# A change to a kernel

A Trainium2 kernel in raw Bass. Each change is traced through the code before it is run; then its result is given, and at the end why.

## The inputs

From the reference program:

~~~python
D_MODEL = 2048
BATCH = 1
SEQ = 128
DEPTH = 1
DEC_BATCH = 1
DEC_SEQ = 512
PAST_LEN = 128
GRID_W = 64
NA_HEADS = 8
NA_HEAD_DIM = 64
NA_WIDTH = NA_HEADS * NA_HEAD_DIM
NA_WIN_ROWS = 8
NA_WIN_COLS = 16
SG_GROUPS = 4
SG_GROUP_DIM = 128
SG_WIDTH = SG_GROUPS * SG_GROUP_DIM
SG_CHUNK = 128
RW_HEADS = 16
RW_HEAD_DIM = 64
RW_WIDTH = RW_HEADS * RW_HEAD_DIM
DECAY_LORA = 64
AAA_LORA = 64
GATE_LORA = 128
N_EXPERTS = 16
D_EXPERT = 1024
CAPACITY_FACTOR = 2
N_MOD = 6
NORM_EPS = 1e-6
GN_EPS = 64e-5
IN_COLS = 3 * NA_WIDTH + 2 * SG_WIDTH + 3 * RW_WIDTH + DECAY_LORA + AAA_LORA + GATE_LORA
kernel_name = 'hybrid_diffusion_natten_sgu_rwkv7_ec_step'
_drawn_inputs = setup_inputs
def setup_inputs(seed: int = 0) -> dict:
    key = jax.random.key(seed)
    ks = iter(jax.random.split(key, 40))
    L, D = DEPTH, D_MODEL
    def nrm(shape, scale):
        return scale * jax.random.normal(next(ks), shape, jnp.float32)
    return {
        'x_prompt': nrm((BATCH, SEQ, D), 1.0),
        'x_sample': nrm((DEC_BATCH, DEC_SEQ, D), 1.0),
        'cache_k': nrm((DEC_BATCH, L, PAST_LEN, NA_HEADS, NA_HEAD_DIM), 1.0),
        'cache_v': nrm((DEC_BATCH, L, PAST_LEN, NA_HEADS, NA_HEAD_DIM), 1.0),
        'state_wkv': nrm((DEC_BATCH, L, 2, RW_HEADS, RW_HEAD_DIM, RW_HEAD_DIM), 1.0),
        'c': nrm((DEC_BATCH, D), 1.0),
        'c_ctx': nrm((D,), 1.0),
        'w_ada': nrm((L, D, N_MOD * D), 0.5 * D ** -0.5),
        'b_ada': nrm((L, N_MOD * D), 0.02),
        'g_pre_mix': 1.0 + nrm((L, D), 0.02),
        'g_post_mix': 1.0 + nrm((L, D), 0.02),
        'g_pre_ffn': 1.0 + nrm((L, D), 0.02),
        'g_post_ffn': 1.0 + nrm((L, D), 0.02),
        'w_in': nrm((L, D, IN_COLS), D ** -0.5),
        'na_rpb': nrm((L, NA_HEADS, 2 * NA_WIN_ROWS - 1, 2 * NA_WIN_COLS - 1), 0.1),
        'sg_gain': 1.0 + nrm((L, SG_WIDTH), 0.02),
        'sg_w': nrm((L, SG_GROUPS, SG_CHUNK, SG_CHUNK), SG_CHUNK ** -0.5),
        'sg_b': 1.0 + nrm((L, SG_GROUPS, SG_CHUNK), 0.02),
        'rw_w0': jax.random.uniform(next(ks), (L, 2, RW_WIDTH), jnp.float32, -5.0, 0.0),
        'rw_w2': nrm((L, 2, DECAY_LORA, RW_WIDTH), 0.1 * DECAY_LORA ** -0.5),
        'rw_a0': nrm((L, 2, RW_WIDTH), 0.1),
        'rw_a2': nrm((L, 2, AAA_LORA, RW_WIDTH), 0.5 * AAA_LORA ** -0.5),
        'rw_g2': nrm((L, GATE_LORA, RW_WIDTH), GATE_LORA ** -0.5),
        'rw_kk': 0.85 + nrm((L, RW_WIDTH), 0.02),
        'rw_ka': 1.0 + nrm((L, RW_WIDTH), 0.02),
        'rw_rk': nrm((L, RW_HEADS, RW_HEAD_DIM), 0.1),
        'rw_ln_w': 1.0 + nrm((L, RW_WIDTH), 0.02),
        'rw_ln_b': nrm((L, RW_WIDTH), 0.02),
        'w_out': nrm((L, D, D), D ** -0.5),
        'w_router': nrm((L, D, N_EXPERTS), D ** -0.5),
        'w_gate': nrm((L, N_EXPERTS, D, D_EXPERT), D ** -0.5),
        'w_up': nrm((L, N_EXPERTS, D, D_EXPERT), D ** -0.5),
        'w_down': nrm((L, N_EXPERTS, D_EXPERT, D), D_EXPERT ** -0.5),
    }
def setup_inputs(seed=0):
    import zlib
    import numpy as np
    out = dict(_drawn_inputs(seed))
    spreads = {}
    factors = {'g_post_mix': 2.748,
     'g_post_ffn': 8.0,
     'na_rpb': 4.195,
     'sg_gain': 4.995,
     'sg_b': 3.567,
     'rw_w2': 6.546,
     'rw_kk': 3.505,
     'rw_ln_w': 4.347,
     'rw_ln_b': 8.0}
    for name, (base, spread) in spreads.items():
        noise = np.random.default_rng([zlib.crc32(name.encode()), seed]).standard_normal(out[name].shape)
        drawn = base * np.exp(spread * noise) if base else spread * noise
        out[name] = __import__('jax').numpy.asarray(drawn.astype(out[name].dtype))
    for name, factor in factors.items():
        out[name] = (out[name] * factor).astype(out[name].dtype)
    return out
~~~

## The kernel

This version passes the check below. Parts that the changes do not touch are left out, as marked.

~~~python
from contextlib import ExitStack
import numpy as np
import concourse.bass as bass
from concourse import mybir
F32 = mybir.dt.float32
ALU = mybir.AluOpType
ACT = mybir.ActivationFunctionType
AX_X = mybir.AxisListType.X
P = 128
D = 2048
KD = D // P
TP, TS = 128, 512
T = TP + TS
NT = T // P
GRID_W, NAH, DH = 64, 8, 64
NAW = NAH * DH
SGG = 4
RW = 1024
NPAIR = RW // P
CK = 64
NCK = T // CK
NCP = TP // CK
NE, DE = 16, 1024
CAPS, CAPP = 2 * TS // NE, 2 * TP // NE
NCOL = 3 * NAW + 2 * 512 + 3 * RW + 256
NAW_C = 16
NORM_EPS, GN_EPS = 1e-6, 64e-5
NEG = -1.0e30
W2 = 2 * GRID_W - 1
NR = 2 * (TS // GRID_W) - 1
ZQ, ZK, ZU, ZR, ZKC, ZV, ZX = 0, 4, 8, 12, 20, 28, 36
NZ = 38
class Chain:
    def __init__(self, eng, sem):
        self.eng, self.sem, self.n = eng, sem, 0
    def link(self, ins):
        self.n += 1
        ins.then_inc(self.sem, 1)
        self.eng.wait_ge(self.sem, self.n)
def dram_ap(ap, offset, dims):
# ... lines 41 to 50 stand in the diff
        def sem(name):
            return nc.alloc_semaphore(name)
        cond = sb("ada_cond", [2 * KD, P])
        cond_s = sb("ada_cond_silu", [2 * KD, P])
        ident = sb("ada_ident", [P, P])
        cond_t = sb("ada_cond_t", [P, 2, KD])
# ... lines 57 to 128 stand in the diff
    MR = 4
    WB = 256
    NBLK = NCOL // WB
    KINDS = "zzvzs" + "z" * 7
    H0 = 5
    ZROW = [ZQ, ZK, None, ZU, None]
    with ExitStack() as ctx:
        def sb(name, shape):
            return ctx.enter_context(nc.sbuf_tensor(name, shape, F32))
        def sem(name):
            return nc.alloc_semaphore(name)
        ident = sb("pj_ident", [P, P])
        xt = sb("pj_x", [P, 2, D])
        junk = sb("pj_junk", [P, D])
        ssq = sb("pj_ssq", [P, NT])
        rstd = sb("pj_rstd", [P, NT])
        rr = sb("pj_rr", [P, NT])
        modr = sb("pj_modr", [5 * KD, P])
# ... lines 147 to 149 left out
        ring = sb("pj_ring", [P, 2, KD, WB])
        stage = sb("pj_stage", [P, 4, 768])
        cond = sb("pj_cond", [P, 2 * KD])
# ... lines 153 to 155 left out
        ps = ctx.enter_context(nc.psum_tensor("pj_ps", [P, 8, 512], F32))
# ... lines 157 to 160 left out
        turned, h_act, h_dve = sem("pj_turned"), sem("pj_hact"), sem("pj_hdve")
# ... lines 162 to 183 left out
        def _(sp):
            for t in range(NT):
                if t >= 2:
                    sp.wait_ge(turned, 4 * (t - 1))
                sp.dma_start(xt[:, t % 2, :], x_rows(t)).then_inc(x_in[t % 2], 16)
                if t == 0:
                    sp.dma_start(ident[:], ident_d).then_inc(const_in, 16)
                    for i, (cnd, part) in enumerate(((0, 0), (0, 1), (1, 0), (1, 1))):
                        sp.dma_start(modr[i * KD:(i + 1) * KD, :],
                                     mod_d[cnd, part * D:(part + 1) * D].rearrange("(k p) -> k p", p=P)).then_inc(const_in, 16)
                    sp.dma_start(modr[4 * KD:5 * KD, :], g_pre.rearrange("o (k p) -> (o k) p", p=P)).then_inc(const_in, 16)
                    sp.dma_start(cond[:], cond_d).then_inc(const_in, 16)
                if t == 1:
                    for b in range(2):
                        sp.dma_start(ring[:, b, :, :], w_cols(b)).then_inc(w_got[b], 16)
            def load(h, half, kind):
                sp.wait_ge(col_done, 4 * h + 2 * half - 2)
                sp.dma_start(ring[:, half, :, :], w_cols(2 * h + half)).then_inc(w_got[half], 16)
# ... lines 202 to 209 left out
            sp.wait_ge(turned, 4 * NT)
            sp.wait_ge(col_done, 2 * (NBLK - 1))
            for i in range(4):
                sp.dma_start(m_tiles[i], bcast_rows(b_ada, (2 + i) * D, D, 2)).then_inc(m_bias, 16)
            for i in range(4):
                sp.wait_ge(m_rows, i + 1)
                sp.dma_start(mod_d[:, (2 + i) * D:(3 + i) * D], m_tiles[i]).then_inc(m_out, 16)
# ... lines 217 to 237 left out
        def _(act):
            for t in range(NT):
# ... lines 240 to 243 left out
                for q in (0, 2):
                    act.wait_ge(turned, 4 * t + q + 1)
                    act.wait_ge(mod_ready, 1)
                    for j in range(4):
                        k, cnd = 4 * q + j, min(t, 1)
                        a = nc.scalar.activation(hT[:, k, t * P:(t + 1) * P], ps[:, (4 * t + q) % 4, j * P:(j + 1) * P],
                                                 ACT.Identity, scale=gsc[:, cnd, k:k + 1],
                                                 bias=modt[:, 2 * cnd, k:k + 1])
# ... lines 252 to 267 left out
        def _(dve):
            ch = Chain(dve, dchain)
# ... lines 270 to 307 left out
            def accumulate(g, k):
                w = m_ring[:, (k // 2) % MR, k % 2, :]
                for cnd in range(2):
                    acc = m_acc[:, bass.ds(g, 1), cnd, :].rearrange("p o n -> p (o n)")
# ... lines 312 to 326 left out
            for i in range(4):
                dve.wait_ge(m_summed, i + 1)
                base = 4 * ((i + 1) % 2)
                nc.vector.tensor_tensor(m_tiles[i], ps[0:2, base:base + 4, :].rearrange("p b n -> p (b n)"), m_tiles[i], ALU.add).then_inc(m_rows, 1)
        @block.tensor
        def _(pe):
            pe.wait_ge(const_in, 16 * 7)
            pe.transpose(ps[:, 4, 0:5 * KD], modr[:], ident[0:5 * KD, 0:5 * KD]).then_inc(mod_turned, 1)
            for t in range(NT):
                pe.wait_ge(rs_done, 3 * t + 3)
                for q in range(4):
                    if t:
                        pe.wait_ge(h_dve if q % 2 else h_act, 2 * (t - 1) + q // 2 + 1)
                    for j in range(4):
                        k = 4 * q + j
                        mm = pe.transpose(ps[:, (4 * t + q) % 4, j * P:(j + 1) * P], xt[:, t % 2, k * P:(k + 1) * P], ident[:])
                    mm.then_inc(turned, 1)
            pe.wait_ge(h_act, 2 * NT)
            pe.wait_ge(h_dve, 2 * NT)
            def multiply(h, half, kind):
# ... lines 347 to 351 left out
                for j in range(2):
                    if kind == "z":
                        for dst, t0, t1 in ((ps[:, base + 2 * j, :], TP, T), (ps[:, base + 2 * j + 1, 0:TP], 0, TP)):
                            for k in range(KD):
                                mm = pe.matmul(dst, ring[:, half, k, j * P:(j + 1) * P], hT[:, k, t0:t1],
                                               start=(k == 0), stop=(k == KD - 1))
                    else:
                        for t, bank, c0 in (((0, 0, 0), (1, 1, 0)), ((2, 2, 0), (3, 2, WB), (4, 3, 0)))[j]:
                            for k in range(KD):
                                mm = pe.matmul(ps[:, base + bank, c0:c0 + WB], hT[:, k, t * P:(t + 1) * P], ring[:, half, k, :],
                                               start=(k == 0), stop=(k == KD - 1))
                    mm.then_inc(col_done, 1)
            over_blocks(pe, multiply)
            pe.wait_ge(picked, 1)
            pe.wait_ge(mac, 32 * NMG)
            for i in range(4):
                if i == 0:
                    pe.wait_ge(ev_act, 2 * (NBLK - 1))
                    pe.wait_ge(ev_dve, 2 * (NBLK - 1))
                elif i == 1:
                    pe.wait_ge(ev_act, 2 * NBLK)
                    pe.wait_ge(ev_dve, 2 * NBLK)
                else:
                    pe.wait_ge(m_rows, i - 1)
                for b in range(4):
                    g, c0 = (i * D + b * 512) // MC, (i * D + b * 512) % MC
                    for cnd in range(2):
# ... lines 379 to 386 stand in the diff
        def sem(name):
            return nc.alloc_semaphore(name)
        ident = sb("gk_ident", [P, P])
        vs = sb("gk_vs", [P, NT, SGG, P])
        sq = sb("gk_sq", [P, NT, SGG, P])
        gain = sb("gk_gain", [P, SGG, P])
        ws = sb("gk_ws", [P, SGG, P])
        wst = sb("gk_wst", [P, SGG, P])
        brow = sb("gk_brow", [1, SGG, P])
        ones = sb("gk_ones", [1, P])
        ss, sr, rs = sb("gk_ss", [P, NT * SGG]), sb("gk_sr", [P, NT * SGG]), sb("gk_rs", [P, NT * SGG])
# ... lines 398 to 470 stand in the diff
                for t in range(NT):
                    dst = ps[:, 4 + g, 0:P] if t == 0 else ps[:, g, (t - 1) * P:t * P]
                    pe.matmul(dst, vs[:, t, g, :], wst[:, g, :], start=True, stop=False)
                    mm = pe.matmul(dst, ones[:], brow[:, g, :], start=False, stop=True)
                    if t == 0 or t == NT - 1:
# ... lines 476 to 495 stand in the diff
            nc.vector.memset(blk[0:DH, 0:DH], 1.0)
# ... lines 497 to 527 stand in the diff
                nc.vector.tensor_tensor(ob[:, g, 0:TP], ps[:, 4 + g, 0:TP], ut[:, g, 0:TP], ALU.mult).then_inc(gated, 1)
                dve.wait_ge(mixd, 2 * g + 2)
                nc.vector.tensor_tensor(ob[:, g, TP:T], ps[:, g, :], ut[:, g, TP:T], ALU.mult).then_inc(gated, 1)
def block_attention(nc, z_d, v_d, cache_k, cache_v, ident_d, bias_d, o_d, new_k, new_v):
    GR = TS // GRID_W
    QS = DH ** -0.5
    U = NT
    NB = 4
    with ExitStack() as ctx:
        def sb(name, shape):
            return ctx.enter_context(nc.sbuf_tensor(name, shape, F32))
        def sem(name):
            return nc.alloc_semaphore(name)
        ident = sb("at_ident", [P, P])
        colmask = sb("at_colmask", [P, GRID_W])
        bias = sb("at_bias", [P, NB, TS + TP])
        qt = sb("at_qt", [P, T])
        ktile = sb("at_kt", [P, T])
# ... lines 546 to 555 left out
        ps_s = ctx.enter_context(nc.psum_tensor("at_ps_s", [P, 2, 1024], F32))
        ps_t = ctx.enter_context(nc.psum_tensor("at_ps_t", [P, 1024], F32))
        ps_o = ctx.enter_context(nc.psum_tensor("at_ps_o", [P, 2, 512], F32))
        pre_in = sem("at_pre_in")
        pair_in, pair_used, bias_ready, bias_used = (sem(f"at_{n}") for n in ("pairin", "pairused", "biasrdy", "biasused"))
        bias_in = [sem(f"at_biasin{i}") for i in range(NB)]
        kct_t, kct_r, q_ready = sem("at_kctt"), sem("at_kctr"), sem("at_qready")
        scored, maxed, negd, expd, rcd, normed, turned, ptd, pvd = (sem(f"at_{n}") for n in
# ... lines 564 to 570 left out
        def _(sp):
            def load_bias(p, n):
                sp.wait_ge(bias_used, p * 8 + n + 1)
                for r2 in range(2):
                    row = (2 * p + n // 4) * NR + (GR - 1) - 2 * (n % 4) - r2
                    sp.dma_start(bias[r2 * GRID_W:(r2 + 1) * GRID_W, n % NB, 0:TS].rearrange("c (r k) -> c r k", k=GRID_W),
                                 toep[bass.ds(row, GR)].rearrange("r c k -> c r k")).then_inc(bias_in[n % NB], 16)
            sp.dma_start(ident[:], ident_d).then_inc(pre_in, 16)
            with sp.Fori(0, NAH // 2) as p:
# ... lines 580 to 583 left out
                sp.dma_start(qt[:], z_d[bass.ds(ZQ + p, 1)].rearrange("o p t -> p (o t)")).then_inc(pair_in, 16)
                sp.dma_start(ktile[:], z_d[bass.ds(ZK + p, 1)].rearrange("o p t -> p (o t)")).then_inc(pair_in, 16)
# ... lines 586 to 590 left out
            sp.wait_ge(nk_out, 16 * (NAH // 2))
            sp.wait_ge(nv_out, 16 * (NAH // 2))
            sp.wait_ge(o_out, 16 * (NAH // 2))
        @block.gpsimd
        def _(pool):
# ... lines 596 to 600 left out
            for r2 in range(2):
                rows = slice(r2 * GRID_W, (r2 + 1) * GRID_W)
# ... lines 603 to 609 left out
            pool.sem_inc(bias_used, NB)
            with pool.Fori(0, NAH // 2) as p:
                for n in range(8):
                    pool.wait_ge(bias_in[n % NB], p * 64 + (n // NB + 1) * 32)
# ... lines 614 to 628 left out
        def _(pe):
            pe.wait_ge(pre_in, 16)
            with pe.Fori(0, NAH // 2) as p:
# ... lines 632 to 637 left out
                def scores(u):
# ... lines 639 to 641 left out
                    if tile == 0:
                        mm = pe.matmul(ps_s[:, s, 512:512 + TP], qpad[:, hh, 0:TP], ktile[:, 0:TP], start=True, stop=True)
                    else:
                        pe.matmul(ps_s[:, s, 0:512], qpad[:, hh, tile * P:(tile + 1) * P], ktile[:, TP:T], start=True, stop=True)
                        mm = pe.matmul(ps_s[:, s, 512:512 + P], qpad[:, hh, tile * P:(tile + 1) * P], kct[:], start=True, stop=True)
                    mm.then_inc(scored, 1)
                def values(u):
# ... lines 649 to 652 left out
                    for j in range(first, 5):
                        tr = pe.transpose(ps_t[:, j * P:(j + 1) * P], pr[:, u % 2, j * P:(j + 1) * P], ident[:])
# ... lines 655 to 661 left out
                    for j in range(first, 5):
# ... lines 663 to 668 left out
                        mm = pe.matmul(dst, vv, pt[:, u % 2, j * P:(j + 1) * P], start=(j == first), stop=(j == 4))
# ... lines 670 to 744 left out
def block_rwkv(nc, z_d, kk_d, par_d, w2, a2, state, ident_d, o_raw_d, state_out):
# ... lines 746 to 751 left out
    HEADS = (slice(0, DH), slice(DH, P))
# ... lines 753 to 778 left out
    with ExitStack() as ctx:
        def sb(name, shape):
            return ctx.enter_context(nc.sbuf_tensor("rw_" + name, shape, F32))
        def sem(name):
            return nc.alloc_semaphore("rw_" + name)
        eye, par, pp = sb("eye", [P, DH]), sb("par", [P, 72]), sb("pp", [P, 10])
# ... lines 785 to 789 left out
        rt, kt, vt, kk = sb("rt", [P, T]), sb("kt", [P, T]), sb("vt", [P, T]), sb("kk", [P, T])
# ... lines 791 to 802 left out
        tt = sb("tt", [P, 2, NCK, CK])
# ... lines 804 to 810 left out
        once_in, loads, loads_free, made = sem("once"), sem("loads"), sem("loadsfree"), sem("made")
        job, act_ev, dve_ev = sem("job"), sem("actev"), sem("dveev")
        par_ready, xwa_ready = sem("parrdy"), sem("xwardy")
# ... lines 814 to 1212 left out
        def sb(name, shape):
            return ctx.enter_context(nc.sbuf_tensor("ro_" + name, shape, F32))
        def sem(name):
            return nc.alloc_semaphore("ro_" + name)
        par, g2s, sx = sb("par", [P, 72]), sb("g2s", [P, RW]), sb("sx", [P, T])
        mean_w, sum_w, eps = sb("mean_w", [P, P]), sb("sum_w", [P, P]), sb("eps", [P, 1])
        o, rt, kt, vt = (sb(n, [P, 2, T]) for n in ("o", "r", "k", "v"))
        sq, rs, bo = (sb(n, [P, 2, T]) for n in ("sq", "rs", "bo"))
        ps = [ctx.enter_context(nc.psum_tensor(f"ro_{n}", [P, 1024], F32)) for n in ("mean", "var", "bonus", "gate")]
        once, made, sx_done, ch = sem("once"), sem("made"), sem("sx"), sem("ch")
# ... lines 1223 to 1303 left out
        def sb(name, shape):
            return ctx.enter_context(nc.sbuf_tensor("op_" + name, shape, F32))
        def sem(name):
            return nc.alloc_semaphore("op_" + name)
        ot, stage = sb("ot", [P, KD, T]), sb("stage", [P, 2, NT, WB])
        gains = sb("gains", [P, D])
        ps = ctx.enter_context(nc.psum_tensor("op_ps", [P, 8, 512], F32))
# ... lines 1311 to 1370 left out
        def sb(name, shape):
            return ctx.enter_context(nc.sbuf_tensor("mi_" + name, shape, F32))
        def sem(name):
            return nc.alloc_semaphore("mi_" + name)
        ident, wr, eps = sb("ident", [P, P]), sb("wr", [P, KD, NE]), sb("eps", [P, 1])
# ... lines 1376 to 1381 left out
        ps = ctx.enter_context(nc.psum_tensor("mi_ps", [P, 8, 512], F32))
        once, made, rows_ready = sem("once"), sem("made"), sem("rows")
        loads = (sem("load0"), sem("load1"))
        ss1, sd1, x1r, ss2, sd2, h2r, turned, h2te, routed, mxd, expd, affd, atd, ate = (sem(n) for n in
            ("ss1", "sd1", "x1", "ss2", "sd2", "h2", "turned", "h2te", "routed", "mxd", "expd", "affd", "atd", "ate"))
# ... lines 1387 to 1481 left out
def load_expert(sp, weights, ring, slot_in, e, r, n, used=None):
# ... lines 1483 to 1495 left out
def block_select(nc, afft_d, ident_d, weights, ring, slot_in, tok, gate, ffn_d):
    ROWS = CAPS + CAPP
    with ExitStack() as ctx:
        def sb(name, shape, dt=F32):
            return ctx.enter_context(nc.sbuf_tensor("se_" + name, shape, dt))
        ident, wk = sb("ident", [P, P]), sb("wk", [NE, T])
# ... lines 1502 to 1504 left out
        ps = ctx.enter_context(nc.psum_tensor("se_ps", [P, 512], F32))
        once, found, turned, done, zeroed, out = (nc.alloc_semaphore("se_" + n) for n in ("once", "found", "turned", "done", "zeroed", "out"))
# ... lines 1507 to 1541 left out
def block_experts(nc, tok, gate, h2_d, ident_d, weights, ring, slot_in, ffn_d):
    RING = len(slot_in)
    GU, DN = 16, 8
    PER = GU + DN
    M = CAPS + CAPP
    GROUPS = (slice(0, 32), slice(32, 64), slice(64, M))
    with ExitStack() as ctx:
        def sb(name, shape):
            return ctx.enter_context(nc.sbuf_tensor("ex_" + name, shape, F32))
        def sem(name):
            return nc.alloc_semaphore("ex_" + name)
        ident, gcol = sb("ident", [P, P]), sb("gcol", [M, 1])
# ... lines 1554 to 1556 left out
        ps = ctx.enter_context(nc.psum_tensor("ex_ps", [P, 8, 512], F32))
        once, slot_used = sem("once"), sem("used")
        x_in, x_turned, x_act, x_dve = sem("xin"), sem("xturned"), sem("xa"), sem("xv")
        g_ready, gu_done, silu_done, up1_done, hid_done = sem("g"), sem("gu"), sem("silu"), sem("up1"), sem("hid")
# ... lines 1561 to 1601 left out
        def _(pe):
# ... lines 1603 to 1641 left out
            def down(e, n0, it, between=None):
# ... lines 1643 to 1647 left out
                for k in range(8):
                    slot_ready(n0 + k, it)
                    w = ring[:, (n0 + k) % RING]
                    for c in range(3):
                        for rows in GROUPS:
                            pe.matmul(ps[rows, 3 + c, :], hidt[:, k, rows], w[:, c * 512:(c + 1) * 512], start=(k == 0), stop=(k == 7))
                        rows = GROUPS[c]
                        mm = pe.matmul(ps[96:96 + rows.stop - rows.start, 3 + c, :], hidt[:, k, rows], w[:, 3 * 512:4 * 512], start=(k == 0), stop=(k == 7))
# ... lines 1656 to 1724 left out
        def _(dve):
# ... lines 1726 to 1728 left out
            def hidden(e):
                nc.vector.tensor_copy(gcol[:], gate[:, bass.ds(e, 1)]).then_inc(g_ready, 1)
                dve.wait_ge(g_ready, e + 1)
                for h in range(2):
                    dve.wait_ge(silu_done, 2 * e + h + 1)
# ... lines 1734 to 1763 left out
def block_final(nc, x1_d, ffn_d, mod_d, g_post_ffn, y_prompt, y_sample):
    with ExitStack() as ctx:
        def sb(name, shape):
            return ctx.enter_context(nc.sbuf_tensor("fi_" + name, shape, F32))
        def sem(name):
            return nc.alloc_semaphore("fi_" + name)
        g2, gp = sb("g2", [P, 2, D]), sb("gp", [P, D])
        x, f, junk, st, eps = sb("x", [P, NT, D]), sb("f", [P, NT, D]), sb("junk", [P, D]), sb("st", [P, NT, 3]), sb("eps", [P, 1])
        once, made, ss, done, out = (sem(n) for n in ("once", "made", "ss", "done", "out"))
# ... lines 1773 to 1784 left out
        def _(pool):
            pool.dma_start(gp[:], bcast_rows(g_post_ffn, 0, D)).then_inc(once, 16)
            for cnd in range(2):
                pool.dma_start(g2[:, cnd, :], bcast_rows(mod_d, cnd * 6 * D + 5 * D, D)).then_inc(once, 16)
        @block.scalar
        def _(act):
            act.wait_ge(made, 1)
            for t in range(NT):
                act.wait_ge(loads[t], 32)
                nc.scalar.activation(junk[:], f[:, t, :], ACT.Square, accum_out=st[:, t, 0:1]).then_inc(ss, 1)
                act.wait_ge(ss, 2 * t + 1)
                nc.scalar.activation(st[:, t, 1:2], st[:, t, 0:1], ACT.Sqrt, scale=1.0 / D, bias=eps[:]).then_inc(ss, 1)
        @block.vector
        def _(dve):
            link = Chain(dve, nc.alloc_semaphore("fi_ch")).link
            nc.vector.memset(eps[:], NORM_EPS).then_inc(made, 1)
            dve.wait_ge(once, 48)
            for cnd in range(2):
                last = nc.vector.tensor_tensor(g2[:, cnd, :], g2[:, cnd, :], gp[:], ALU.mult)
            link(last)
            for t in range(NT):
                dve.wait_ge(ss, 2 * t + 2)
                link(nc.vector.reciprocal(st[:, t, 2:3], st[:, t, 1:2]))
                link(nc.vector.scalar_tensor_tensor(f[:, t, :], f[:, t, :], st[:, t, 2:3], g2[:, min(t, 1), :], ALU.mult, ALU.mult))
                nc.vector.tensor_tensor(x[:, t, :], x[:, t, :], f[:, t, :], ALU.add).then_inc(done, 1)
def trunk(nc, a, s):
    with nc.cleanup_on_exit():
# ... lines 1812 to 1828 stand in the diff
    states = "a b d h v k -> (a b d) h v k"
    block_rwkv(nc, s["z"], s["kk"], s["par"], a["rw_w2"], a["rw_a2"], a["state_wkv"].rearrange(states), s["ident"],
               s["o_raw"], a["new_state_wkv"].rearrange(states))
def trunk_experts(nc, a, s):
    with ExitStack() as ctx:
        consts = ctx.enter_context(nc.sbuf_tensor("mix_consts", [P, 2, 3, D], F32))
        with nc.sbuf_tensor("w_out_ring", [P, 2, KD, 512], F32) as w_ring:
            w_got = [nc.alloc_semaphore(f"w_out_got{i}") for i in range(2)]
            block_rwkv_output(nc, s["z"], s["o_raw"], s["par"], a["rw_g2"], a["w_out"], w_ring, w_got, s["o"])
            block_output_projection(nc, s["o"], a["w_out"], w_ring, w_got, s["mod"], a["g_post_mix"], a["g_pre_ffn"], consts, s["mixed"])
        block_middle(nc, a["x_prompt"], a["x_sample"], s["mixed"], consts, a["w_router"],
                     s["ident"], s["x1"], s["h2"], s["afft"])
    with ExitStack() as ctx:
        ring = ctx.enter_context(nc.sbuf_tensor("experts_ring", [P, 12, 2048], F32))
        tok = ctx.enter_context(nc.sbuf_tensor("experts_tok", [CAPS + CAPP, NE], mybir.dt.uint32))
        gate = ctx.enter_context(nc.sbuf_tensor("experts_gate", [CAPS + CAPP, NE], F32))
        slot_in = [nc.alloc_semaphore(f"experts_slot{i}") for i in range(12)]
        weights = (a["w_gate"], a["w_up"], a["w_down"])
        block_select(nc, s["afft"], s["ident"], weights, ring, slot_in, tok, gate, s["ffn"])
        block_experts(nc, tok, gate, s["h2"], s["ident"], weights, ring, slot_in, s["ffn"])
    block_final(nc, s["x1"], s["ffn"], s["mod"], a["g_post_ffn"], a["y_prompt"], a["y_sample"])
_INS = ["x_prompt", "x_sample", "cache_k", "cache_v", "state_wkv", "c", "c_ctx", "w_ada", "b_ada", "g_pre_mix", "g_post_mix",
        "g_pre_ffn", "g_post_ffn", "w_in", "na_rpb", "sg_gain", "sg_w", "sg_b", "rw_w0", "rw_w2", "rw_a0", "rw_a2", "rw_g2",
        "rw_kk", "rw_ka", "rw_rk", "rw_ln_w", "rw_ln_b", "w_out", "w_router", "w_gate", "w_up", "w_down"]
_OUTS = [("y_prompt", (1, TP, D)), ("y_sample", (1, TS, D)), ("new_cache_k", (1, 1, TP, NAH, DH)),
         ("new_cache_v", (1, 1, TP, NAH, DH)), ("new_state_wkv", (1, 1, 2, 16, DH, DH))]
_SCRATCH = [("mod", (2, 6 * D)), ("cond", (P, 2 * KD)), ("ident", (P, P)), ("z", (NZ, P, T)), ("v", (NT, P, NAW)), ("vs", (NT, P, 512)),
            ("bias", (NAH * 15, GRID_W * (2 * GRID_W - 1))), ("par", (P, 72)), ("kk", (NPAIR, P, T)), ("o", (KD, P, T)),
            ("o_raw", (NPAIR, P, T)), ("mixed", (NT, P, D)), ("x1", (NT, P, D)), ("h2", (NT, P, D)), ("afft", (NE, T)), ("ffn", (NT, P, D))]
# ... lines 1858 to 1872 left out
~~~

## The check

Each version is built for the chip and then run in the instruction-level simulator with its race detector on. The run must end, and the outputs must be finite and agree with the reference within bounds. A version can fail by a data race, a semaphore race, a deadlock, NaN or inf, wrong values, a read of memory that it has not written, or a refusal by the build. The simulator fills memory that was never written with NaN and refuses most reads of bytes that still belong to an earlier tile.

## Change 1, to the kernel above

~~~diff
--- before.py
+++ after.py
@@ -41,10 +41,11 @@
     return bass.AP(tensor=ap.tensor, offset=ap.offset + offset, ap=[list(d) for d in dims])
 def bcast_rows(ap, offset, n, rows=P):
     return dram_ap(ap, offset, [[0, rows], [1, n]])
-def block_modulation(nc, c, c_ctx, w_ada, b_ada, mod_d, cond_d, ident_d):
-    G, NB = 1, 8
+def block_modulation(nc, c, c_ctx, w_ada, b_ada, vectors, rpb, mod_d, cond_d, ident_d, bias_d, par_d):
+    NB, TILES = 8, 4
     GC = NB * 512
     RING = 4
+    NV = sum(v_rows for _, v_rows in vectors)
     with ExitStack() as ctx:
         def sb(name, shape):
             return ctx.enter_context(nc.sbuf_tensor(name, shape, F32))
@@ -57,72 +58,82 @@
         ring = sb("ada_ring", [P, RING, GC])
         bias = sb("ada_bias", [2, GC])
         rows = sb("ada_rows", [2, GC])
-        acc = ctx.enter_context(nc.psum_tensor("ada_acc", [P, NB, 512], F32))
+        vrow, par, table = sb("ada_vrow", [NV, P]), sb("ada_par", [P, NV]), sb("ada_table", [NAH * NR, W2])
+        acc = ctx.enter_context(nc.psum_tensor("ada_acc", [P, NB // TILES, 512], F32))
+        turn = ctx.enter_context(nc.psum_tensor("ada_turn", [P, 512], F32))
         cond_in, bias_in, ident_made, ident_out = (sem(n) for n in ("ada_cond_in", "ada_bias_in", "ada_id", "ada_id_out"))
         silu_done, cond_turned, cond_ready = sem("ada_silu"), sem("ada_turned"), sem("ada_condready")
         w_in = [sem(f"ada_w{i}") for i in range(RING)]
         k_used, rows_ready, rows_out = (sem(n) for n in ("ada_kused", "ada_rows_rdy", "ada_out"))
+        filled, rpb_in, table_out, vec_in, par_turned, par_ready = (sem("ada_" + n) for n in ("filled", "rpbin", "tabout", "vecin", "parturned", "parrdy"))
         block = ctx.enter_context(nc.Block())
         @block.sync
         def _(sp):
             sp.dma_start(cond[0:KD, :], c_ctx.rearrange("(k p) -> k p", p=P)).then_inc(cond_in, 16)
             sp.dma_start(cond[KD:2 * KD, :], c.rearrange("o (k p) -> (o k) p", p=P)).then_inc(cond_in, 16)
-            for n in range(G * KD):
-                g, k = n // KD, n % KD
-                if n >= RING:
-                    sp.wait_ge(k_used, n - RING + 1)
-                sp.dma_start(ring[:, n % RING, :], w_ada[0, k * P:(k + 1) * P, g * GC:(g + 1) * GC]).then_inc(w_in[n % RING], 16)
+            for k in range(KD):
+                if k >= RING:
+                    sp.wait_ge(k_used, k - RING + 1)
+                sp.dma_start(ring[:, k % RING, :], w_ada[0, k * P:(k + 1) * P, 0:GC]).then_inc(w_in[k % RING], 16)
         @block.gpsimd
         def _(pool):
+            nc.gpsimd.memset(table[:], NEG).then_inc(filled, 1)
             nc.gpsimd.memset(ident[:], 0.0).then_inc(ident_made, 1)
             pool.wait_ge(ident_made, 1)
             nc.gpsimd.affine_select(out=ident[:], in_=ident[:], compare_op=ALU.not_equal, fill=1.0, base=0,
                                     pattern=[[-1, P]], channel_multiplier=1).then_inc(ident_made, 1)
             pool.wait_ge(ident_made, 2)
             pool.dma_start(ident_d, ident[:]).then_inc(ident_out, 16)
+            pool.wait_ge(filled, 1)
+            pool.dma_start(table[:, GRID_W - NAW_C:GRID_W + NAW_C - 1], rpb[0].rearrange("h r c -> (h r) c")).then_inc(rpb_in, 16)
+            pool.wait_ge(rpb_in, 16)
+            pool.dma_start(bias_d.rearrange("r (c w) -> r c w", w=W2),
+                           table[:].unsqueeze(1).to_broadcast([NAH * NR, GRID_W, W2])).then_inc(table_out, 16)
             pool.wait_ge(ident_out, 16)
+            pool.wait_ge(table_out, 16)
         @block.scalar
         def _(act):
-            for g in range(G):
-                if g:
-                    act.wait_ge(rows_ready, g)
-                act.dma_start(bias[:], bcast_rows(b_ada, g * GC, GC, 2)).then_inc(bias_in, 16)
-                if g == 0:
-                    act.wait_ge(cond_in, 32)
-                    nc.scalar.activation(cond_s[:], cond[:], ACT.Silu).then_inc(silu_done, 1)
-                act.wait_ge(rows_ready, g + 1)
-                act.dma_start(mod_d[:, g * GC:(g + 1) * GC], rows[:]).then_inc(rows_out, 16)
+            r = 0
+            for v, n in vectors:
+                act.dma_start(vrow[r:r + n, :], v).then_inc(vec_in, 16)
+                r += n
+            act.dma_start(bias[:], bcast_rows(b_ada, 0, GC, 2)).then_inc(bias_in, 16)
+            act.wait_ge(cond_in, 32)
+            nc.scalar.activation(cond_s[:], cond[:], ACT.Silu).then_inc(silu_done, 1)
             act.wait_ge(cond_ready, 1)
             act.dma_start(cond_d, cond_t[:].rearrange("p c k -> p (c k)")).then_inc(rows_out, 16)
-            act.wait_ge(rows_out, 16 * (G + 1))
+            act.wait_ge(par_ready, 1)
+            act.dma_start(par_d, par[:]).then_inc(rows_out, 16)
+            act.wait_ge(rows_ready, 1)
+            act.dma_start(mod_d[:, 0:GC], rows[:]).then_inc(rows_out, 16)
+            act.wait_ge(rows_out, 48)
         @block.tensor
         def _(pe):
             pe.wait_ge(silu_done, 1)
             pe.wait_ge(ident_made, 2)
-            pe.transpose(acc[:, 0, 0:2 * KD], cond_s[:], ident[0:2 * KD, 0:2 * KD]).then_inc(cond_turned, 1)
+            pe.transpose(turn[:, 0:2 * KD], cond_s[:], ident[0:2 * KD, 0:2 * KD]).then_inc(cond_turned, 1)
             pe.wait_ge(cond_ready, 1)
-            for n in range(G * KD):
-                g, k = n // KD, n % KD
-                pe.wait_ge(w_in[n % RING], 16 * (n // RING + 1))
-                if k == 0 and g:
-                    pe.wait_ge(rows_ready, g)
+            pe.wait_ge(vec_in, 16 * len(vectors))
+            pe.transpose(turn[:, 2 * KD:2 * KD + NV], vrow[:], ident[0:NV, 0:NV]).then_inc(par_turned, 1)
+            for k in range(KD):
+                pe.wait_ge(w_in[k % RING], 16 * (k // RING + 1))
                 for b in range(NB):
-                    mm = pe.matmul(acc[0:2, b, :], cond_t[:, :, k], ring[:, n % RING, b * 512:(b + 1) * 512],
-                                   start=(k == 0), stop=(k == KD - 1))
+                    mm = pe.matmul(acc[32 * (b % TILES):32 * (b % TILES) + 2, b // TILES, :], cond_t[:, :, k],
+                                   ring[:, k % RING, b * 512:(b + 1) * 512], start=(k == 0), stop=(k == KD - 1))
                 mm.then_inc(k_used, 1)
         @block.vector
         def _(dve):
             dve.wait_ge(cond_turned, 1)
-            nc.vector.tensor_copy(cond_t[:].rearrange("p c k -> p (c k)"), acc[:, 0, 0:2 * KD]).then_inc(cond_ready, 1)
-            for g in range(G):
-                dve.wait_ge(k_used, KD * (g + 1))
-                dve.wait_ge(bias_in, 16 * (g + 1))
-                if g:
-                    dve.wait_ge(rows_out, 16 * g)
-                for b in range(NB):
-                    tt = nc.vector.tensor_tensor(rows[:, b * 512:(b + 1) * 512], acc[0:2, b, :],
-                                                 bias[:, b * 512:(b + 1) * 512], ALU.add)
-                tt.then_inc(rows_ready, 1)
+            nc.vector.tensor_copy(cond_t[:].rearrange("p c k -> p (c k)"), turn[:, 0:2 * KD]).then_inc(cond_ready, 1)
+            dve.wait_ge(par_turned, 1)
+            nc.vector.tensor_copy(par[:], turn[:, 2 * KD:2 * KD + NV]).then_inc(par_ready, 1)
+            dve.wait_ge(k_used, KD)
+            dve.wait_ge(bias_in, 16)
+            for b in range(NB):
+                r = 32 * (b % TILES)
+                tt = nc.vector.tensor_tensor(rows[:, b * 512:(b + 1) * 512], acc[r:r + 2, b // TILES, :],
+                                             bias[:, b * 512:(b + 1) * 512], ALU.add)
+            tt.then_inc(rows_ready, 1)
 def block_projection(nc, x_prompt, x_sample, g_pre, w_in, w_ada, b_ada, cond_d, mod_d, ident_d, z_d, v_d, vs_d):
     MC, MG0 = 1024, 3
     NMG = 4 * D // MC
@@ -379,8 +390,8 @@
                         mm = pe.matmul(ps[0:2, 4 * ((i + 1) % 2) + b, :], pick[:, cnd, :], m_acc[:, g, cnd, c0:c0 + 512],
                                        start=(cnd == 0), stop=(cnd == 1))
                 mm.then_inc(m_summed, 1)
-def block_gating_and_keys(nc, z_d, vs_d, sg_gain, sg_w, sg_b, vectors, rpb, ident_d, bias_d, par_d, kk_d, o_d):
-    NV = sum(v_rows for _, v_rows in vectors)
+def block_gating_and_keys(nc, z_d, vs_d, sg_gain, sg_w, sg_b, ident_d, par_d, kk_d, o_d):
+    PB = 4
     with ExitStack() as ctx:
         def sb(name, shape):
             return ctx.enter_context(nc.sbuf_tensor(name, shape, F32))
@@ -398,73 +409,62 @@
         eps = sb("gk_eps", [P, 2])
         ut = sb("gk_ut", [P, SGG, T])
         ob = sb("gk_ob", [P, SGG, T])
-        vrow = sb("gk_vrow", [NV, P])
-        par = sb("gk_par", [P, NV])
+        par = sb("gk_par", [P, 72])
         blk = sb("gk_blk", [P, P])
         kt = sb("gk_kt", [P, NPAIR, T])
-        k2 = sb("gk_k2", [P, 2, T])
-        nrm = sb("gk_nrm", [P, 2, T])
+        k2 = sb("gk_k2", [P, PB, T])
+        nrm = sb("gk_nrm", [P, NPAIR, T])
         ps = ctx.enter_context(nc.psum_tensor("gk_ps", [P, 8, 512], F32))
-        small_in, vs_in, ut_in, k_in = sem("gk_small"), sem("gk_vsin"), sem("gk_utin"), sem("gk_kin")
+        par_in, k_in = sem("gk_parin"), (sem("gk_kin0"), sem("gk_kin1"))
+        small_in, vs_in, ut_in = sem("gk_small"), sem("gk_vsin"), sem("gk_utin")
         made, made_eps = sem("gk_made"), sem("gk_mdeps")
         turned, copied, dch = sem("gk_turned"), sem("gk_copied"), sem("gk_dch")
         ssd, srd, vnd, mixd, gated = sem("gk_ssd"), sem("gk_srd"), sem("gk_vnd"), sem("gk_mix"), sem("gk_gated")
-        kkd, sqd, sumd, sqrtd, kkn = sem("gk_kkd"), sem("gk_sqd"), sem("gk_sumd"), sem("gk_sqrtd"), sem("gk_kkn")
+        kkd, sqd, sumd, logd, expd, kkn = (sem("gk_" + n) for n in ("kkd", "sqd", "sumd", "logd", "expd", "kkn"))
         out = sem("gk_out")
-        table = sb("gk_table", [NAH * NR, W2])
-        filled, rpb_in, table_out = sem("gk_filled"), sem("gk_rpbin"), sem("gk_tabout")
         block = ctx.enter_context(nc.Block())
         @block.sync
         def _(sp):
+            sp.dma_start(par[:], par_d).then_inc(par_in, 16)
+            for p in range(0, NPAIR, PB):
+                sp.dma_start(kt[:, p:p + PB, :], z_d[ZKC + p:ZKC + p + PB].rearrange("g p t -> p g t")).then_inc(k_in[p // PB], 16)
+            sp.dma_start(vs[:].rearrange("p t g c -> p t (g c)"), vs_d.rearrange("t p c -> p t c")).then_inc(vs_in, 16)
             sp.dma_start(ident[:], ident_d).then_inc(small_in, 16)
-            r = 0
-            for v, n in vectors:
-                sp.dma_start(vrow[r:r + n, :], v).then_inc(small_in, 16)
-                r += n
             sp.dma_start(ws[:], sg_w[0].rearrange("g p q -> p g q")).then_inc(small_in, 16)
             sp.dma_start(brow[:], sg_b).then_inc(small_in, 16)
             sp.dma_start(gain[:].rearrange("p g c -> p (g c)"), bcast_rows(sg_gain, 0, 512)).then_inc(small_in, 16)
-            sp.dma_start(vs[:].rearrange("p t g c -> p t (g c)"), vs_d.rearrange("t p c -> p t c")).then_inc(vs_in, 16)
             sp.dma_start(ut[:], z_d[ZU:ZU + SGG].rearrange("g p t -> p g t")).then_inc(ut_in, 16)
-            sp.dma_start(kt[:], z_d[ZKC:ZKC + NPAIR].rearrange("g p t -> p g t")).then_inc(k_in, 16)
-            sp.wait_ge(copied, 1)
-            sp.dma_start(par_d, par[:]).then_inc(out, 16)
-            sp.wait_ge(gated, 2 * SGG)
-            sp.dma_start(o_d[4:4 + SGG].rearrange("g p t -> p g t"), ob[:]).then_inc(out, 16)
             for p in range(NPAIR):
                 sp.wait_ge(kkn, p + 1)
                 sp.dma_start(kk_d[p], kt[:, p, :]).then_inc(out, 16)
-            sp.wait_ge(out, 16 * (2 + NPAIR))
+            sp.wait_ge(gated, 2 * SGG)
+            sp.dma_start(o_d[4:4 + SGG].rearrange("g p t -> p g t"), ob[:]).then_inc(out, 16)
+            sp.wait_ge(out, 16 * (1 + NPAIR))
         @block.gpsimd
         def _(pool):
             nc.gpsimd.memset(ones[:], 1.0)
             nc.gpsimd.memset(eps[:, 0:1], NORM_EPS)
             nc.gpsimd.memset(eps[:, 1:2], 1e-12).then_inc(made, 1)
-            nc.gpsimd.memset(table[:], NEG).then_inc(filled, 1)
-            pool.wait_ge(filled, 1)
-            pool.dma_start(table[:, GRID_W - NAW_C:GRID_W + NAW_C - 1], rpb[0].rearrange("h r c -> (h r) c")).then_inc(rpb_in, 16)
-            pool.wait_ge(rpb_in, 16)
-            pool.dma_start(bias_d.rearrange("r (c w) -> r c w", w=W2),
-                           table[:].unsqueeze(1).to_broadcast([NAH * NR, GRID_W, W2])).then_inc(table_out, 16)
-            pool.wait_ge(table_out, 16)
         @block.tensor
         def _(pe):
-            pe.wait_ge(small_in, 16 * (4 + len(vectors)))
-            pe.transpose(ps[:, 0, 0:NV], vrow[:], ident[0:NV, 0:NV]).then_inc(turned, 1)
+            pe.wait_ge(made, 2)
+            def sums(p0):
+                for p in range(p0, p0 + PB):
+                    pe.wait_ge(sqd, p + 1)
+                    b = 2 * (p % PB)
+                    if p >= PB:
+                        pe.wait_ge(logd, p - PB + 1)
+                    pe.matmul(ps[:, b, :], blk[:], k2[:, p % PB, 0:512], start=True, stop=True)
+                    pe.matmul(ps[:, b + 1, 0:T - 512], blk[:], k2[:, p % PB, 512:T], start=True, stop=True).then_inc(sumd, 1)
+            sums(0)
+            sums(PB)
+            pe.wait_ge(logd, NPAIR)
+            pe.wait_ge(small_in, 64)
             for g in range(SGG):
-                tr = pe.transpose(ps[:, 1, g * P:(g + 1) * P], ws[:, g, :], ident[:])
+                tr = pe.transpose(ps[:, 0, g * P:(g + 1) * P], ws[:, g, :], ident[:])
             tr.then_inc(turned, 1)
-            pe.wait_ge(made, 2)
-            for p in range(NPAIR):
-                pe.wait_ge(sqd, p + 1)
-                b = 2 + 2 * (p % 3)
-                if p >= 3:
-                    pe.wait_ge(sqrtd, p - 2)
-                pe.matmul(ps[:, b, :], blk[:], k2[:, p % 2, TP:T], start=True, stop=True)
-                pe.matmul(ps[:, b + 1, 0:TP], blk[:], k2[:, p % 2, 0:TP], start=True, stop=True).then_inc(sumd, 1)
+            pe.wait_ge(copied, 1)
             pe.wait_ge(vnd, 1)
-            pe.wait_ge(copied, 2)
-            pe.wait_ge(sqrtd, NPAIR)
             for g in range(SGG):
                 if g >= 4:
                     pe.wait_ge(gated, 2 * (g - 3))
@@ -476,20 +476,26 @@
                         mm.then_inc(mixd, 1)
         @block.scalar
         def _(act):
+            act.wait_ge(made, 2)
+            def flat(p):
+                b = 2 * (p % PB)
+                return ps[:, b:b + 2, :].rearrange("p b n -> p (b n)")[:, 0:T]
+            for p0 in range(0, NPAIR, PB):
+                for p in range(p0, p0 + PB):
+                    act.wait_ge(kkd, p + 1)
+                    if p >= PB:
+                        act.wait_ge(sumd, p - PB + 1)
+                    nc.scalar.activation(k2[:, p % PB, :], kt[:, p, :], ACT.Square).then_inc(sqd, 1)
+                for p in range(p0, p0 + PB):
+                    act.wait_ge(sumd, p + 1)
+                    nc.scalar.activation(nrm[:, p, :], flat(p), ACT.Ln, bias=eps[:, 1:2]).then_inc(logd, 1)
+                for p in range(p0, p0 + PB):
+                    act.wait_ge(logd, p + 1)
+                    nc.scalar.activation(nrm[:, p, :], nrm[:, p, :], ACT.Exp, scale=-0.5).then_inc(expd, 1)
             act.wait_ge(ssd, 1)
-            act.wait_ge(made, 2)
-            nc.scalar.activation(sr[:], ss[:], ACT.Sqrt, scale=1.0 / P, bias=eps[:, 0:1]).then_inc(srd, 1)
-            for p in range(NPAIR):
-                act.wait_ge(kkd, p + 1)
-                if p >= 2:
-                    act.wait_ge(sumd, p - 1)
-                nc.scalar.activation(k2[:, p % 2, :], kt[:, p, :], ACT.Square).then_inc(sqd, 1)
-                act.wait_ge(sumd, p + 1)
-                b = 2 + 2 * (p % 3)
-                if p >= 2:
-                    act.wait_ge(kkn, p - 1)
-                nc.scalar.activation(nrm[:, p % 2, TP:T], ps[:, b, :], ACT.Sqrt, bias=eps[:, 1:2])
-                nc.scalar.activation(nrm[:, p % 2, 0:TP], ps[:, b + 1, 0:TP], ACT.Sqrt, bias=eps[:, 1:2]).then_inc(sqrtd, 1)
+            nc.scalar.activation(sr[:], ss[:], ACT.Ln, scale=1.0 / P, bias=eps[:, 0:1]).then_inc(srd, 1)
+            act.wait_ge(srd, 1)
+            nc.scalar.activation(rs[:], sr[:], ACT.Exp, scale=-0.5).then_inc(srd, 1)
         @block.vector
         def _(dve):
             ch = Chain(dve, dch)
@@ -497,31 +503,27 @@
             nc.vector.memset(blk[0:DH, DH:P], 0.0)
             nc.vector.memset(blk[DH:P, 0:DH], 0.0)
             nc.vector.memset(blk[DH:P, DH:P], 1.0).then_inc(made, 1)
-            dve.wait_ge(turned, 1)
-            nc.vector.tensor_copy(par[:], ps[:, 0, 0:NV]).then_inc(copied, 1)
-            dve.wait_ge(turned, 2)
-            nc.vector.tensor_copy(wst[:].rearrange("p g c -> p (g c)"), ps[:, 1, :]).then_inc(copied, 1)
-            dve.wait_ge(copied, 1)
-            dve.wait_ge(k_in, 16)
+            dve.wait_ge(par_in, 16)
             for p in range(NPAIR):
+                if p % PB == 0:
+                    dve.wait_ge(k_in[p // PB], 16)
                 nc.vector.tensor_scalar(kt[:, p, :], kt[:, p, :], par[:, p:p + 1], None, ALU.mult).then_inc(kkd, 1)
             dve.wait_ge(vs_in, 16)
             ch.link(nc.vector.tensor_tensor(sq[:], vs[:], vs[:], ALU.mult))
             nc.vector.tensor_reduce(ss[:], sq[:].rearrange("p t g c -> p (t g) c"), AX_X, ALU.add).then_inc(ssd, 1)
+            dve.wait_ge(small_in, 64)
+            for t in range(NT):
+                vn = nc.vector.tensor_tensor(vs[:, t], vs[:, t], gain[:], ALU.mult)
+            ch.link(vn)
             for p in range(NPAIR):
-                dve.wait_ge(sqrtd, p + 1)
-                ch.link(nc.vector.reciprocal(nrm[:, p % 2, :], nrm[:, p % 2, :]))
+                dve.wait_ge(expd, p + 1)
                 dve.wait_ge(kkd, p + 1)
-                nc.vector.tensor_tensor(kt[:, p, :], kt[:, p, :], nrm[:, p % 2, :], ALU.mult).then_inc(kkn, 1)
-                if p == 1:
-                    dve.wait_ge(srd, 1)
-                    ch.link(nc.vector.reciprocal(rs[:], sr[:]))
-                    v3 = vs[:].rearrange("p t g c -> p (t g) c")
-                    ch.link(nc.vector.tensor_tensor(v3, v3, rs[:].unsqueeze(2).to_broadcast([P, NT * SGG, P]), ALU.mult))
-                    dve.wait_ge(small_in, 16 * (4 + len(vectors)))
-                    for t in range(NT):
-                        vn = nc.vector.tensor_tensor(vs[:, t], vs[:, t], gain[:], ALU.mult)
-                    vn.then_inc(vnd, 1)
+                nc.vector.tensor_tensor(kt[:, p, :], kt[:, p, :], nrm[:, p, :], ALU.mult).then_inc(kkn, 1)
+            dve.wait_ge(turned, 1)
+            nc.vector.tensor_copy(wst[:].rearrange("p g c -> p (g c)"), ps[:, 0, :]).then_inc(copied, 1)
+            dve.wait_ge(srd, 2)
+            v3 = vs[:].rearrange("p t g c -> p (t g) c")
+            nc.vector.tensor_tensor(v3, v3, rs[:].unsqueeze(2).to_broadcast([P, NT * SGG, P]), ALU.mult).then_inc(vnd, 1)
             dve.wait_ge(ut_in, 16)
             for g in range(SGG):
                 dve.wait_ge(mixd, 2 * g + 1)
@@ -1812,17 +1814,16 @@
         trunk_mixers(nc, a, s)
     trunk_experts(nc, a, s)
 def trunk_mixers(nc, a, s):
-    block_modulation(nc, a["c"], a["c_ctx"], a["w_ada"], a["b_ada"], s["mod"], s["cond"], s["ident"])
-    block_projection(nc, a["x_prompt"], a["x_sample"], a["g_pre_mix"], a["w_in"], a["w_ada"], a["b_ada"], s["cond"], s["mod"], s["ident"],
-                     s["z"], s["v"], s["vs"])
     def channel_rows(ap):
         if ap.shape[-1] == DH:
             return ap.rearrange("a (k two) d -> (a k) (two d)", two=2)
         return ap.rearrange("a (k p) -> (a k) p" if len(ap.shape) == 2 else "a b (k p) -> (a b k) p", p=P)
     vectors = [(channel_rows(a[n]), NPAIR * (2 if n in ("rw_w0", "rw_a0") else 1))
                for n in ("rw_kk", "rw_ka", "rw_rk", "rw_ln_w", "rw_ln_b", "rw_w0", "rw_a0")]
-    block_gating_and_keys(nc, s["z"], s["vs"], a["sg_gain"], a["sg_w"], a["sg_b"], vectors, a["na_rpb"], s["ident"], s["bias"], s["par"],
-                          s["kk"], s["o"])
+    block_modulation(nc, a["c"], a["c_ctx"], a["w_ada"], a["b_ada"], vectors, a["na_rpb"], s["mod"], s["cond"], s["ident"], s["bias"], s["par"])
+    block_projection(nc, a["x_prompt"], a["x_sample"], a["g_pre_mix"], a["w_in"], a["w_ada"], a["b_ada"], s["cond"], s["mod"], s["ident"],
+                     s["z"], s["v"], s["vs"])
+    block_gating_and_keys(nc, s["z"], s["vs"], a["sg_gain"], a["sg_w"], a["sg_b"], s["ident"], s["par"], s["kk"], s["o"])
     flat = "a b c h d -> (a b c) (h d)"
     block_attention(nc, s["z"], s["v"], a["cache_k"].rearrange(flat), a["cache_v"].rearrange(flat), s["ident"],
                     s["bias"], s["o"], a["new_cache_k"].rearrange(flat), a["new_cache_v"].rearrange(flat))
~~~

### Trace

1. The diff, in its order.
   - `block_modulation` gains `vectors`, `rpb`, `bias_d`, `par_d`. `G` goes. `acc` becomes 2 banks, `turn` 1 bank, and `vrow`, `par`, `table` and six semaphores arrive. SP, Pool, ACT, PE and DVE are rewritten around them.
   - `block_gating_and_keys` loses the `vrow` and `table` work and loads `par`. It splits `k_in` in two, uses `k2` with 4 slots and `nrm` with 8, and replaces `sqrtd` by `logd` and `expd`.
   - SP, PE, ACT and DVE of that block are reordered.
   - `trunk_mixers` builds `vectors` first and passes the new arguments.

2. Modulation matmuls. `acc[32 * (b % TILES):32 * (b % TILES) + 2, b // TILES, :]`: b=0 gives partitions 0-1 of bank 0, b=3 partitions 96-97 of bank 0, b=4 partitions 0-1 of bank 1, b=7 partitions 96-97 of bank 1. Do four interleaved groups with `start=(k == 0)` in one bank wipe each other? The Trainium skill (PSUM) states that a first matmul clears the bank only over the quadrants it writes, M=2 rounding to one quadrant, and that groups in different quadrants are independent. Each b owns its bank and quadrant, so its sum survives k=0..15. These are column tiles with K=128, not different row tiles, and each output starts at 0/32/64/96.

3. Ring and count. k=0..3 load without waiting; k=4 waits `k_used` 1; k=15 waits 12, so k=11 is done. PE at k=15 waits `w_in[3]` ≥ 64, the fourth load of that slot. DVE waits `k_used` 16. The increment sits on b=7, and matmuls complete in program order, so all eight groups are final.

4. DVE evacuation. At b=7, `acc[96:98, 1, :]` plus `bias[0:2, ...]` goes into `rows[0:2, ...]`. One PSUM input and one SBUF input do not trip the rule on two SBUF inputs in different quadrants; fp32 and 2 partitions agree. `rows_ready` reaches 1 on the last, and ACT waits for it before the mod DMA.

5. `turn`. PE writes columns 0:32; DVE copies after `cond_turned` and signals `cond_ready`. PE waits for that, then writes columns 32:104. DVE reads those after `par_turned`. Could PE write the bank while DVE reads? The `cond_ready` wait closes the first pair, and later matmuls use only the `acc` banks.

6. `vrow`. Rows are 8+8+8+8+8+16+16 = 72, each DMA adding 16, and PE waits 16*7 = 112. All 72 rows are filled; `ident` came through `ident_made` 2. `par` is [128, 72], matching `("par", (P, 72))`. ACT waits `par_ready` before the DMA. `rows_out` gets cond, par, mod = 48, the final wait. No cycle: `vec_in` DMAs are issued first on ACT, and `par_ready` needs PE and DVE steps that depend only on cond, vec and ident.

7. Pool. The table memset signals `filled`, which is waited before the rpb DMA into columns 48:79 (31 wide, 120 rows). `rpb_in` 16 precedes the broadcast out. `ident_out` and `table_out` are both awaited before the block ends. `bias_d` is written before attention reads it, `par_d` before the gating block reads it.

8. Gating SP. `small_in` now counts ident, ws, brow, gain = 64, and both waiters use 64. `par` has `par_in`; `kt` halves 0:4 and 4:8 use separate semaphores, waited at p=0 and p=4. The `out` count is 8 kk plus 1 ob = 9*16, matching `16 * (1 + NPAIR)`. The removed `par_d` store has no remaining wait.

9. k2 slots. ACT squares p=0..3 after `kkd`; p=4 waits `sumd` 1, p=7 waits 4. Slot 0 is rewritten only after both matmuls of p=0, since `sumd` is on the second. PE at p=4 waits `sqd` 5 and `logd` 1; at p=7, `logd` 4.

10. Key banks. p=0 uses banks 0,1; p=3 uses 6,7; p=4 reuses 0,1. `flat(p)` reads 640 columns from bank b: 512 plus `T - 512` = 128 written ones. Nothing unwritten is read. Reading across two banks in one instruction is allowed by the Trainium skill (Advanced Engine Details). The bank 0 rewrite at p=4 follows Ln of p=0 through `logd` 1, so PE and ACT do not meet.

11. Deadlock between ACT and PE? ACT order: squares 0-3, Ln 0-3, Exp 0-3, squares 4-7, Ln 4-7, Exp 4-7. Ln 0 needs `sumd` 1, which needs only `sqd` 1. Square 7 needs `sumd` 4, reached without the second half. Ln 7 needs `sumd` 8, for which PE needs `logd` 4 and `sqd` 8, both earlier on ACT. It drains.

12. `nrm` in place. Exp p waits `logd` p+1, so Ln p has landed. All eight slots are distinct, so the removed `kkn` wait is not needed. DVE waits `expd` p+1, then multiplies `kt`; Square p's read finished before Exp p through `sqd`, `sumd` and `logd`. `kkd` p+1 covers DVE's own write.

13. Gain path on DVE. `sq` from `vs` is linked, so `vs` is free for the gain multiply; the reduce reads only `sq`. The five writes to `vs[:, t]` end in `ch.link(vn)`; does linking the last suffice? The queue is strict FIFO and the linked one is the youngest. Then DVE waits `srd` 2 and reads `rs`, written by the second ACT op after its own `srd` 1 wait. ACT's `ssd` wait stands after the Exps, and DVE issued `ssd` before any `expd` wait, so no cycle.

14. Values. exp(-0.5·ln(s+1e-12)) equals 1/sqrt(s+1e-12); with scale 1/P and eps the same identity holds for `rs`. Sums of squares are non-negative, plus eps, so Ln stays finite. Gain before rs commutes.

15. Transposes. PE waits `logd` 8 before bank 0, so every Ln read is over. `turned` 1 has a single increment; DVE copies bank 0, `copied` 1, and PE waits it before mixing overwrites bank 0. `vnd` 1 covers `vs`. Mixing uses banks g and 4+g, all released by `logd` 8. `made` collects Pool and DVE and everyone waits for the total of 2.

16. DVE waits all eight `expd` before `turned`, while PE's transposes need only `logd` 8 and `small_in`: no loop. SP waits `kkn` before `gated`, both reachable. `nrm` and `k2` add about 20 KiB to a block near 100 KiB, far from the limit. Six more semaphores arrive overall; the total is not formable from printed lines.

17. Weighing. No step left an open fault. The riskiest new access is four interleaved accumulation groups sharing one `acc` bank, closed by `32 * (b % TILES)`, which gives each its own quadrant. Next is bank 0 passing from Ln to transposes, closed by `pe.wait_ge(logd, NPAIR)`. A pass is forecast; residual risk lies in the unprinted semaphore total and the builder's view of the offset PSUM read.

Verdict before the run: it passes the check (chance of passing: 88 in 100).

### Result

The version passed the check. It also gave the right result on a Trainium2 chip.

## Why change 1 passed

A near version failed with a semaphore race:

~~~text
SemaphoreRace: DVE (I-2570) waits for semaphore $156 gk_kin >= 16, which can be met by SP (I-2392) (incremented it to 16) and also by SP (I-2393) (incremented it to 32): on hardware the wait may pass after either.
~~~

From that version to this one:

~~~diff
--- before.py
+++ after.py
@@ -416,6 +416,6 @@
         nrm = sb("gk_nrm", [P, NPAIR, T])
         ps = ctx.enter_context(nc.psum_tensor("gk_ps", [P, 8, 512], F32))
-        par_in = sem("gk_parin")
-        small_in, vs_in, ut_in, k_in = sem("gk_small"), sem("gk_vsin"), sem("gk_utin"), sem("gk_kin")
+        par_in, k_in = sem("gk_parin"), (sem("gk_kin0"), sem("gk_kin1"))
+        small_in, vs_in, ut_in = sem("gk_small"), sem("gk_vsin"), sem("gk_utin")
         made, made_eps = sem("gk_made"), sem("gk_mdeps")
         turned, copied, dch = sem("gk_turned"), sem("gk_copied"), sem("gk_dch")
@@ -428,5 +428,5 @@
             sp.dma_start(par[:], par_d).then_inc(par_in, 16)
             for p in range(0, NPAIR, PB):
-                sp.dma_start(kt[:, p:p + PB, :], z_d[ZKC + p:ZKC + p + PB].rearrange("g p t -> p g t")).then_inc(k_in, 16)
+                sp.dma_start(kt[:, p:p + PB, :], z_d[ZKC + p:ZKC + p + PB].rearrange("g p t -> p g t")).then_inc(k_in[p // PB], 16)
             sp.dma_start(vs[:].rearrange("p t g c -> p t (g c)"), vs_d.rearrange("t p c -> p t c")).then_inc(vs_in, 16)
             sp.dma_start(ident[:], ident_d).then_inc(small_in, 16)
@@ -507,5 +507,5 @@
             for p in range(NPAIR):
                 if p % PB == 0:
-                    dve.wait_ge(k_in, 16 * (p // PB + 1))
+                    dve.wait_ge(k_in[p // PB], 16)
                 nc.vector.tensor_scalar(kt[:, p, :], kt[:, p, :], par[:, p:p + 1], None, ALU.mult).then_inc(kkd, 1)
             dve.wait_ge(vs_in, 16)
~~~

The place most easily broken is the split load of `kt`. SP issues both halves back to back with no wait between them, so both are in flight while DVE waits for the first. The line that holds is `.then_inc(k_in[p // PB], 16)`, paired with `dve.wait_ge(k_in[p // PB], 16)`: each semaphore has one DMA behind it, so 16 means that this half has landed.

The near version gave both DMAs one `k_in` and waited for 16 at p=0. The message names exactly that wait on `gk_kin`, met by either of two SP increments, to 16 or to 32. The second wait, for 32, was the full total and is not the one named.

The deciding rule comes from the message. The Trainium skill (DMA: Bandwidth & Descriptors) agrees: up to 16 engines finish independently, and two DMAs in flight sharing a semaphore can fill a partial count before the earlier one has landed. In the near version DVE could then scale `kt` columns not yet loaded; that outcome was not run.

Three other counts that several DMAs share are waited on only at their full totals: `small_in` at 64 for four DMAs, `vec_in` at 112 for seven and `rows_out` at 48 for three. Each `w_in` semaphore is waited on at partial counts, but there `k_used` holds back the next load of the slot until the matmuls on the earlier one are done.

The trace in hindsight. The forecast was right. Step 8 decided it: "`kt` halves 0:4 and 4:8 use separate semaphores, waited at p=0 and p=4". It records the protecting fact but not why one semaphore would fail, and step 17 ranks the `acc` quadrants and bank 0 as the riskiest places instead.

The recount agrees on 72 vector rows, 9*16 for `out`, 20 KiB added by `k2` and `nrm`, and six more semaphores.

Step 17 leaves open the semaphore total and "the builder's view of the offset PSUM read"; the pass settles both for the build. The right result on the chip supports the quadrant reasoning of step 2 and the two-bank read of step 10.

To carry over. When one load is split into several DMAs issued without a wait between them, check every wait for less than their total: each part consumed early can be given its own semaphore, or the next DMA held back as `k_used` does for `w_in`, while a semaphore shared by DMAs with no wait between them is sound only when waited on for the full count.
